# Removal of the debugging paths (early stop, tensor dumps) and unused names from the whole two-layer kernel builder

A Trainium2 kernel in raw Bass, reviewed for correctness before it was run.

## The reference

~~~python
import math
import jax, jax.numpy as jnp
from jax import lax
import numpy as np
D_MODEL = 1024
BATCH = 1
SEQ = 512
DEPTH = 2
CHUNK = 64
N_MIXERS = 4
MIX_WIDTH = D_MODEL
GROUP_WIDTH = MIX_WIDTH // N_MIXERS
N_HEADS = 4
HEAD_DIM = GROUP_WIDTH // N_HEADS
CONV_WIDTH = 4
GDN_DK = HEAD_DIM
GDN_DV = HEAD_DIM
DIFF_DH = HEAD_DIM // 2
DIFF_DV = HEAD_DIM
Q_BLOCK = 128
REL_BUCKETS = 32
REL_MAX_DIST = 128
RG_C = 8.0
RG_BLOCKS = N_HEADS
RG_BLOCK_W = GROUP_WIDTH // RG_BLOCKS
GLA_DK = HEAD_DIM // 2
GLA_DV = HEAD_DIM
GLA_RANK = 16
GLA_TAU = 16.0
D_FF = 2816
N_EXPERTS = 8
TOP_K = 2
D_FF_EXPERT = 3584
MOE_BLOCK = 128
N_DENSE = (DEPTH + 1) // 2
N_MOE = DEPTH // 2
EPS = 1e-6
SPLIT_SIZES = (
    N_HEADS * GDN_DK, N_HEADS * GDN_DK, N_HEADS * GDN_DV, N_HEADS * GDN_DV, N_HEADS, N_HEADS,
    N_HEADS * 2 * DIFF_DH, N_HEADS * 2 * DIFF_DH, N_HEADS * DIFF_DV,
    GROUP_WIDTH, GROUP_WIDTH,
    N_HEADS * GLA_DK, N_HEADS * GLA_DK, N_HEADS * GLA_DV, N_HEADS * GLA_DV, GLA_RANK,
)
D_IN = sum(SPLIT_SIZES)
SPLIT_POINTS = tuple(int(v) for v in np.cumsum(SPLIT_SIZES)[:-1])
GDN_CONV_CH = N_HEADS * (2 * GDN_DK + GDN_DV)
kernel_name = 'hybrid_parallel_heads_chunk_causal_encoder'
f32 = jnp.float32
def rmsnorm(x, g):
    xf = x.astype(f32)
    y = xf * lax.rsqrt(jnp.mean(xf * xf, axis=-1, keepdims=True) + EPS)
    return (y * g.astype(f32)).astype(x.dtype)
def l2norm(x):
    return x * lax.rsqrt(jnp.sum(x * x, axis=-1, keepdims=True) + EPS)
def causal_dwconv(x, w):
    S = x.shape[1]
    width = w.shape[0]
    xp = jnp.pad(x, ((0, 0), (width - 1, 0), (0, 0)))
    y = xp[:, 0:S] * w[0]
    for j in range(1, width):
        y = y + xp[:, j:j + S] * w[j]
    return y
def to_chunks(t):
    B, S, H, d = t.shape
    return t.reshape(B, S // CHUNK, CHUNK, H, d).transpose(0, 3, 1, 2, 4)
def from_chunks(t):
    B, H, N, C, d = t.shape
    return t.transpose(0, 2, 3, 1, 4).reshape(B, N * C, H, d)
def gated_deltanet(q, k, v, gate, beta_logit, alpha_in, conv_w, A_log, dt_bias, norm_g):
    B, S, _ = q.shape
    qkv = jax.nn.silu(causal_dwconv(jnp.concatenate([q, k, v], axis=-1), conv_w.astype(f32)))
    q, k, v = jnp.split(qkv, [N_HEADS * GDN_DK, 2 * N_HEADS * GDN_DK], axis=-1)
    q = l2norm(q.reshape(B, S, N_HEADS, GDN_DK)) * GDN_DK ** -0.5
    k = l2norm(k.reshape(B, S, N_HEADS, GDN_DK))
    v = v.reshape(B, S, N_HEADS, GDN_DV)
    beta = jax.nn.sigmoid(beta_logit)[..., None]
    g = (-jnp.exp(A_log.astype(f32)) * jax.nn.softplus(alpha_in + dt_bias.astype(f32)))[..., None]
    qc, kc, vc, bc = to_chunks(q), to_chunks(k), to_chunks(v), to_chunks(beta)
    G = jnp.cumsum(to_chunks(g)[..., 0], axis=-1)
    idx = jnp.arange(CHUNK)
    causal = idx[:, None] >= idx[None, :]
    strict = idx[:, None] > idx[None, :]
    gamma = jnp.exp(jnp.where(causal, G[..., :, None] - G[..., None, :], -jnp.inf))
    kb = kc * bc
    a_kk = jnp.where(strict, jnp.einsum('bhnid,bhnjd->bhnij', kb, kc) * gamma, 0.0)
    rhs = jnp.concatenate([vc * bc, kb * jnp.exp(G)[..., None]], axis=-1)
    sol = lax.linalg.triangular_solve(a_kk, rhs, left_side=True, lower=True, unit_diagonal=True)
    u, w = sol[..., :GDN_DV], sol[..., GDN_DV:]
    a_qk = jnp.einsum('bhnid,bhnjd->bhnij', qc, kc) * gamma
    qg = qc * jnp.exp(G)[..., None]
    g_last = G[..., -1]
    kd = kc * jnp.exp(g_last[..., None] - G)[..., None]
    dl = jnp.exp(g_last)
    def step(state, xs):
        u_, w_, qg_, aqk_, kd_, dl_ = xs
        v_new = u_ - jnp.einsum('bhck,bhkv->bhcv', w_, state)
        o = jnp.einsum('bhck,bhkv->bhcv', qg_, state) + jnp.einsum('bhij,bhjv->bhiv', aqk_, v_new)
        state = dl_[..., None, None] * state + jnp.einsum('bhck,bhcv->bhkv', kd_, v_new)
        return state, o
    xs = tuple(jnp.moveaxis(t, 2, 0) for t in (u, w, qg, a_qk, kd, dl))
    _, o = lax.scan(step, jnp.zeros((B, N_HEADS, GDN_DK, GDN_DV), f32), xs)
    o = from_chunks(jnp.moveaxis(o, 0, 2))
    o = rmsnorm(o, norm_g) * jax.nn.silu(gate.reshape(B, S, N_HEADS, GDN_DV))
    return o.reshape(B, S, N_HEADS * GDN_DV)
def t5_bucket(rel):
    nb = REL_BUCKETS // 2
    bucket = jnp.where(rel > 0, nb, 0)
    n = jnp.abs(rel)
    max_exact = nb // 2
    large = max_exact + (jnp.log(jnp.maximum(n, 1).astype(f32) / max_exact)
                         / math.log(REL_MAX_DIST / max_exact) * (nb - max_exact)).astype(jnp.int32)
    large = jnp.minimum(large, nb - 1)
    return bucket + jnp.where(n < max_exact, n, large)
def diff_attention(q, k, v, lam_vecs, lam_init, rel_bias, norm_g):
    B, S, _ = q.shape
    q = q.reshape(B, S, N_HEADS, 2, DIFF_DH) * DIFF_DH ** -0.5
    k = k.reshape(B, S, N_HEADS, 2, DIFF_DH)
    v = v.reshape(B, S, N_HEADS, DIFF_DV)
    lv = lam_vecs.astype(f32)
    lam = jnp.exp(jnp.sum(lv[0] * lv[1])) - jnp.exp(jnp.sum(lv[2] * lv[3])) + lam_init
    n_qb = S // Q_BLOCK
    qb = q.reshape(B, n_qb, Q_BLOCK, N_HEADS, 2, DIFF_DH).transpose(1, 0, 3, 4, 2, 5)
    kt = k.transpose(0, 2, 3, 1, 4)
    vt = v.transpose(0, 2, 1, 3)
    kpos = jnp.arange(S)
    table = rel_bias.astype(f32)
    def block(args):
        qblk, bi = args
        qpos = bi * Q_BLOCK + jnp.arange(Q_BLOCK)
        bias = table[t5_bucket(kpos[None, :] - qpos[:, None])].transpose(2, 0, 1)[:, None]
        mask = (kpos[None, :] // CHUNK) <= (qpos[:, None] // CHUNK)
        s = jnp.einsum('bhcqd,bhckd->bhcqk', qblk, kt) + bias
        p = jax.nn.softmax(jnp.where(mask, s, -jnp.inf), axis=-1)
        attn = p[:, :, 0] - lam * p[:, :, 1]
        return jnp.einsum('bhqk,bhkd->bhqd', attn, vt)
    o = lax.map(block, (qb, jnp.arange(n_qb)))
    o = o.transpose(1, 0, 3, 2, 4).reshape(B, S, N_HEADS, DIFF_DV)
    o = rmsnorm(o, norm_g) * (1.0 - lam_init)
    return o.reshape(B, S, N_HEADS * DIFF_DV)
def rglru_block(xb, gb, conv_w, conv_b, w_a, b_a, w_x, b_x, a_param):
    B, S, W = xb.shape
    xc = causal_dwconv(xb, conv_w.astype(f32)) + conv_b.astype(f32)
    xh = xc.reshape(B, S, RG_BLOCKS, RG_BLOCK_W)
    gate_a = jax.nn.sigmoid(jnp.einsum('bsnc,ncd->bsnd', xh, w_a.astype(f32)).reshape(B, S, W) + b_a)
    gate_x = jax.nn.sigmoid(jnp.einsum('bsnc,ncd->bsnd', xh, w_x.astype(f32)).reshape(B, S, W) + b_x)
    log_a = -RG_C * gate_a * jax.nn.softplus(a_param.astype(f32))
    a = jnp.exp(log_a)
    u = xc * gate_x * jnp.sqrt(-jnp.expm1(2.0 * log_a))
    def combine(lhs, rhs):
        return (lhs[0] * rhs[0], rhs[0] * lhs[1] + rhs[1])
    _, h = lax.associative_scan(combine, (a, u), axis=1)
    return h * jax.nn.gelu(gb)
def gla(q, k, v, r, lr, w_lr, b_lr, norm_g):
    B, S, _ = q.shape
    q = q.reshape(B, S, N_HEADS, GLA_DK) * GLA_DK ** -0.5
    k = k.reshape(B, S, N_HEADS, GLA_DK)
    v = v.reshape(B, S, N_HEADS, GLA_DV)
    log_alpha = jax.nn.log_sigmoid(lr @ w_lr.astype(f32) + b_lr.astype(f32)) / GLA_TAU
    log_alpha = log_alpha.reshape(B, S, N_HEADS, GLA_DK)
    qc, kc, vc = to_chunks(q), to_chunks(k), to_chunks(v)
    G = jnp.cumsum(to_chunks(log_alpha), axis=3)
    ref = G[:, :, :, CHUNK // 2:CHUNK // 2 + 1]
    idx = jnp.arange(CHUNK)
    causal = idx[:, None] >= idx[None, :]
    a_in = jnp.einsum('bhnid,bhnjd->bhnij', qc * jnp.exp(G - ref), kc * jnp.exp(ref - G))
    o_intra = jnp.einsum('bhnij,bhnjv->bhniv', jnp.where(causal, a_in, 0.0), vc)
    qg = qc * jnp.exp(G)
    g_last = G[:, :, :, -1]
    kd = kc * jnp.exp(g_last[:, :, :, None, :] - G)
    dl = jnp.exp(g_last)
    def step(state, xs):
        qg_, kd_, v_, dl_ = xs
        o = jnp.einsum('bhck,bhkv->bhcv', qg_, state)
        state = dl_[..., :, None] * state + jnp.einsum('bhck,bhcv->bhkv', kd_, v_)
        return state, o
    xs = tuple(jnp.moveaxis(t, 2, 0) for t in (qg, kd, vc, dl))
    _, o_inter = lax.scan(step, jnp.zeros((B, N_HEADS, GLA_DK, GLA_DV), f32), xs)
    o = from_chunks(o_intra + jnp.moveaxis(o_inter, 0, 2))
    o = rmsnorm(o, norm_g) * jax.nn.silu(r.reshape(B, S, N_HEADS, GLA_DV))
    return o.reshape(B, S, N_HEADS * GLA_DV)
def swiglu(h, w_gate, w_up, w_down):
    return (jax.nn.silu(h @ w_gate) * (h @ w_up)) @ w_down
def moe_swiglu(h, w_router, w_gate, w_up, w_down):
    B, S, D = h.shape
    T = B * S
    hf = h.reshape(T, D)
    logits = (hf @ w_router).astype(f32)
    top_logit, top_e = lax.top_k(logits, TOP_K)
    top_w = jax.nn.softmax(top_logit, axis=-1)
    n_assign = T * TOP_K
    flat_e = top_e.reshape(n_assign)
    order = jnp.argsort(flat_e)
    sorted_e = flat_e[order]
    counts = jnp.bincount(flat_e, length=N_EXPERTS)
    padded = (counts + MOE_BLOCK - 1) // MOE_BLOCK * MOE_BLOCK
    pad_end = jnp.cumsum(padded)
    pad_start = pad_end - padded
    grp_start = jnp.cumsum(counts) - counts
    dest = pad_start[sorted_e] + jnp.arange(n_assign) - grp_start[sorted_e]
    n_blocks = -(-n_assign // MOE_BLOCK) + N_EXPERTS
    n_slots = n_blocks * MOE_BLOCK
    slot_tok = jnp.zeros((n_slots,), jnp.int32).at[dest].set((order // TOP_K).astype(jnp.int32))
    slot_w = jnp.zeros((n_slots,), f32).at[dest].set(top_w.reshape(n_assign)[order])
    block_e = jnp.minimum(jnp.searchsorted(pad_end, jnp.arange(n_blocks) * MOE_BLOCK, side='right'),
                          N_EXPERTS - 1)
    xs = hf[slot_tok].reshape(n_blocks, MOE_BLOCK, D)
    def expert_block(args):
        xb, e = args
        return (jax.nn.silu(xb @ w_gate[e]) * (xb @ w_up[e])) @ w_down[e]
    ys = lax.map(expert_block, (xs, block_e)).reshape(n_slots, D)
    y = jnp.zeros((T, D), f32).at[slot_tok].add(ys.astype(f32) * slot_w[:, None])
    return y.astype(h.dtype).reshape(B, S, D)
def setup_inputs(seed: int = 0) -> dict:
    key = jax.random.key(seed)
    k = jax.random.split(key, 30)
    L = DEPTH
    def nrm(i, shape, scale):
        return jax.random.normal(k[i], shape, f32) * scale
    def gain(i, shape):
        return 1.0 + nrm(i, shape, 0.02)
    A_log = jnp.log(jax.random.uniform(k[4], (L, N_HEADS), f32, 1.0, 16.0))
    dt = jnp.exp(jax.random.uniform(k[5], (L, N_HEADS), f32, math.log(1e-3), math.log(1e-1)))
    dt_bias = dt + jnp.log(-jnp.expm1(-dt))
    sp = -0.5 * jnp.log(jax.random.uniform(k[16], (L, GROUP_WIDTH), f32, 0.81, 0.998))
    a_param = jnp.log(jnp.expm1(sp))
    return {
        'x': nrm(0, (BATCH, SEQ, D_MODEL), 1.0),
        'norm_mix': gain(1, (L, D_MODEL)),
        'w_in': nrm(2, (L, D_MODEL, D_IN), D_MODEL ** -0.5),
        'a_conv': nrm(3, (L, CONV_WIDTH, GDN_CONV_CH), CONV_WIDTH ** -0.5),
        'a_A_log': A_log,
        'a_dt_bias': dt_bias,
        'a_norm': gain(6, (L, GDN_DV)),
        'b_lambda': nrm(7, (L, 4, DIFF_DH), 0.1),
        'b_norm': gain(8, (L, DIFF_DV)),
        'rel_bias': nrm(9, (REL_BUCKETS, N_HEADS), 0.5),
        'c_conv_w': nrm(10, (L, CONV_WIDTH, GROUP_WIDTH), CONV_WIDTH ** -0.5),
        'c_conv_b': nrm(11, (L, GROUP_WIDTH), 0.02),
        'c_w_a': nrm(12, (L, RG_BLOCKS, RG_BLOCK_W, RG_BLOCK_W), RG_BLOCK_W ** -0.5),
        'c_b_a': nrm(13, (L, GROUP_WIDTH), 0.1),
        'c_w_x': nrm(14, (L, RG_BLOCKS, RG_BLOCK_W, RG_BLOCK_W), RG_BLOCK_W ** -0.5),
        'c_b_x': nrm(15, (L, GROUP_WIDTH), 0.1),
        'c_a_param': a_param,
        'd_w_lr': nrm(17, (L, GLA_RANK, N_HEADS * GLA_DK), GLA_RANK ** -0.5),
        'd_b_lr': nrm(18, (L, N_HEADS * GLA_DK), 0.1),
        'd_norm': gain(19, (L, GLA_DV)),
        'w_out': nrm(20, (L, MIX_WIDTH, D_MODEL), MIX_WIDTH ** -0.5),
        'norm_ffn': gain(21, (L, D_MODEL)),
        'ffn_w_gate': nrm(22, (N_DENSE, D_MODEL, D_FF), D_MODEL ** -0.5),
        'ffn_w_up': nrm(23, (N_DENSE, D_MODEL, D_FF), D_MODEL ** -0.5),
        'ffn_w_down': nrm(24, (N_DENSE, D_FF, D_MODEL), D_FF ** -0.5),
        'moe_router': nrm(25, (N_MOE, D_MODEL, N_EXPERTS), D_MODEL ** -0.5),
        'moe_w_gate': nrm(26, (N_MOE, N_EXPERTS, D_MODEL, D_FF_EXPERT), D_MODEL ** -0.5),
        'moe_w_up': nrm(27, (N_MOE, N_EXPERTS, D_MODEL, D_FF_EXPERT), D_MODEL ** -0.5),
        'moe_w_down': nrm(28, (N_MOE, N_EXPERTS, D_FF_EXPERT, D_MODEL), D_FF_EXPERT ** -0.5),
        'norm_final': gain(29, (D_MODEL,)),
    }
def reference(x, norm_mix, w_in, a_conv, a_A_log, a_dt_bias, a_norm, b_lambda, b_norm, rel_bias,
              c_conv_w, c_conv_b, c_w_a, c_b_a, c_w_x, c_b_x, c_a_param, d_w_lr, d_b_lr, d_norm,
              w_out, norm_ffn, ffn_w_gate, ffn_w_up, ffn_w_down, moe_router, moe_w_gate, moe_w_up,
              moe_w_down, norm_final):
    for l in range(DEPTH):
        h = rmsnorm(x, norm_mix[l])
        proj = (h @ w_in[l]).astype(f32)
        (qa, ka, va, ga, ba, aa, qb, kb, vb, xc, gc, qd, kd, vd, rd, lrd) = jnp.split(proj, SPLIT_POINTS, axis=-1)
        o_a = gated_deltanet(qa, ka, va, ga, ba, aa, a_conv[l], a_A_log[l], a_dt_bias[l], a_norm[l])
        lam_init = 0.8 - 0.6 * math.exp(-0.3 * l)
        o_b = diff_attention(qb, kb, vb, b_lambda[l], lam_init, rel_bias, b_norm[l])
        o_c = rglru_block(xc, gc, c_conv_w[l], c_conv_b[l], c_w_a[l], c_b_a[l], c_w_x[l], c_b_x[l], c_a_param[l])
        o_d = gla(qd, kd, vd, rd, lrd, d_w_lr[l], d_b_lr[l], d_norm[l])
        mix = jnp.concatenate([o_a, o_b, o_c, o_d], axis=-1).astype(x.dtype)
        x = x + mix @ w_out[l]
        h = rmsnorm(x, norm_ffn[l])
        if l % 2 == 0:
            x = x + swiglu(h, ffn_w_gate[l // 2], ffn_w_up[l // 2], ffn_w_down[l // 2])
        else:
            x = x + moe_swiglu(h, moe_router[l // 2], moe_w_gate[l // 2], moe_w_up[l // 2], moe_w_down[l // 2])
    return rmsnorm(x, norm_final)
_drawn_inputs = setup_inputs
def setup_inputs(seed=0):
    import zlib
    import numpy as np
    out = dict(_drawn_inputs(seed))
    spreads = {}
    factors = {'a_norm': 12.497,
     'c_b_a': 8.939,
     'd_norm': 13.339,
     'norm_final': 25.216,
     'b_norm': 4.516,
     'c_conv_b': 3.02,
     'c_b_x': 5.15,
     'norm_ffn': 3.789}
    for name, (base, spread) in spreads.items():
        noise = np.random.default_rng([zlib.crc32(name.encode()), seed]).standard_normal(out[name].shape)
        drawn = base * np.exp(spread * noise) if base else spread * noise
        out[name] = __import__('jax').numpy.asarray(drawn.astype(out[name].dtype))
    for name, factor in factors.items():
        out[name] = (out[name] * factor).astype(out[name].dtype)
    return out
~~~

## The kernel before

This version passed the check below.

Parts that the change does not touch are left out, as marked.

~~~python
import math
from contextlib import ExitStack
import numpy as np
import concourse.bass as bass
from concourse import mybir
from concourse.alu_op_type import AluOpType as ALU
F32 = mybir.dt.float32
F32R = mybir.dt.float32r
I32 = mybir.dt.int32
ACT = mybir.ActivationFunctionType
AX = mybir.AxisListType
P = 128
T = 512
NT = T // P
D = 1024
KD = D // P
L = 2
H = 4
HD = 64
CH = 64
NC = T // CH
EPS = 1e-6
NEG = -1e30
FF = 2816
FT = FF // P
NE = 8
FE = 3584
FTE = FE // P
CAP = 208
PASSES = -(-T // CAP)
SLOTS = [(0, 128), (128, CAP - 128)]
WIDTHS = [*range(P, CAP, 8), CAP]
NBANK = 8
CONSTS = [("ident", 128), ("onesblk", 128), ("causal", 128), ("neg", 128), ("levels", 6 * 128), ("blk_a", 256),
          ("blk_d", 256), ("scanmask", 512), ("before", 128), ("ones", 128), ("iota", 256), ("sel", 4 * 128),
          ("selp", 2 * 128), ("idx", 32)]
COFF = {}
# ... lines 38 to 41 left out
CW = _o
PARAMS = [("g_mix", 8), ("g_ffn", 8), ("a_conv", 24), ("c_conv", 8), ("c_cb", 2), ("c_ba", 2), ("c_bx", 2),
          ("c_ap", 2), ("d_bl", 1), ("a_g", 1), ("b_g", 1), ("d_g", 1), ("a_dt", 1), ("a_al", 1)]
POFF = {}
# ... lines 46 to 49 left out
PW = _o
TILES = [["xc0", "xc1", "gc0", "gc1"], ["sm", "qd", "kd", "rd0"], ["rd1", "k0", "k1", "q0"], "vv",
         ["q1", "v0", "v1", "ga0"], ["ga1", "qb0", "qb1", "kb0"], ["kb1"]]
CHUNKS = [n for load in TILES[:3] for n in load] + [("vv", v) for v in range(4)] + [n for load in TILES[4:] for n in load]
CHUNK_AT = [(3, n[1]) if isinstance(n, tuple) else next((i, t.index(n)) for i, t in enumerate(TILES) if n in t)
            for n in CHUNKS]
CONV_A = ["k0", "k1", "q0", "q1", "v0", "v1"]
LEVELS = 6
# ... lines 58 to 92 left out
PER_LAYER = {"conv_c": 2, "conv_a": 6, "silu_a": 6, "rg_loga": 2, "rg_a": 2, "rg_t": 2, "rg_r": 2, "rg_w": 2, "rg_q": 2,
# ... lines 94 to 96 left out
             "kq_n": 4, "a_prod": 4, "mask_lt": LEVELS * NT, "tt0": NT, "qg": 2, "a_state": NC, "neg_max": H * NT,
             "prob": 2 * H * NT, "attn": H * NT, "mix": KD}
class Banks:
    def __init__(self):
        self.count = [0] * NBANK
        self.next = 0
        self.uses = {}
    def take(self, *keys):
        for k in keys:
            b = self.next % NBANK
            self.next += 1
            self.count[b] += 1
            self.uses[k] = (b, self.count[b])
    def loop(self, keys, outer=None):
        per, place = [0] * NBANK, {}
        for i, k in enumerate(keys):
            b = i % NBANK
            per[b] += 1
            place[k] = (b, per[b])
        return place, per
def build(nc, a, out, debug=None):
    ctx = ExitStack()
    debug = debug or {}
    stop = debug.get("stop", "end")
    def sb(name, shape, dt=F32):
        return ctx.enter_context(nc.sbuf_tensor(name, shape, dt))
    sems = {}
    def sem(name):
        if name not in sems:
            sems[name] = ctx.enter_context(nc.semaphore(name))
        return sems[name]
    def of_layer(l, name, n):
        return PER_LAYER[name] * l + n
    def nth_norm(l, w):
        return 2 * l + (w == "f")
    ps = [ctx.enter_context(nc.psum_tensor(f"ps{b}", [P, 512], F32)) for b in range(NBANK)]
# ... lines 133 to 137 left out
    wlr = sb("wlr", [P, L, P])
    router = sb("router", [P, KD, NE])
    lam_in = sb("lam_in", [P, L, 4, 32])
    small = sb("small", [P, 480])
    n_int = sb("n_int", [P, 2 + NE], I32)
    X = sb("X", [P, NT, D])
    with ExitStack() as mixers:
        HT = mixers.enter_context(nc.sbuf_tensor("HT", [P, KD, T], F32))
        MIX = mixers.enter_context(nc.sbuf_tensor("MIX", [P, KD, T], F32))
        M = mixers.enter_context(nc.sbuf_tensor("M", [P, 19488], F32))
        REG = mixers.enter_context(nc.sbuf_tensor("REG", [P, 15360], F32))
    RING = REG[:, 0:12288].rearrange("p (a w) -> p a w", a=3)
    bias = REG[:, 12288:12288 + H * T].rearrange("p (h t) -> p h t", h=H)
    chunk_w = REG[:, 12288:15360].rearrange("p (s w) -> p s w", s=3)
    HTH = sb("HTH", [P, KD, T], F32R)
    HTL = sb("HTL", [P, KD, T], F32R)
    ACTR = sb("ACTR", [P, 2, 4, T], F32R)
    sb("plain", [P, 2048])
    GUR = sb("GUR", [P, 2, 2, 2048], F32R)
    DR = sb("DR", [P, 2, 2048], F32R)
    sb("plain_2", [P, 19488 - 18432 + 4096])
    CHR = sb("CHR", [P, 2, 2, 1024], F32R)
    HTP = sb("HTP", [P, KD, T], F32R)
    def C(name):
        o, w = COFF[name]
        return cst[:, o:o + w]
    def pcol(l, name, j=0, lo=0, hi=P):
        o, _ = POFF[name]
        return par[lo:hi, l, o + j:o + j + 1]
    def m(off, n, width=512):
        v = M[:, off:off + n * width]
        return v.rearrange("p (n w) -> p n w", n=n) if n > 1 else v
    ident = C("ident")
    TMP = 0
    qd, kd = m(6656, 1), m(7168, 1)
    srd = m(7680, 2)
    SQ = m(6656, 4)
    squares = {"d": [SQ[:, 0, :], SQ[:, 1, :]], "b": [SQ[:, 0, :], SQ[:, 1, :]], "a": [SQ[:, 2, :], SQ[:, 3, :]]}
    vv = m(8704, 4)
    sga = m(10752, 2)
    qkb = m(11776, 4)
    sm = m(13824, 1)
    ggc = m(14336, 2)
    PAD = m(15360, 8, 516)
    pads = {n: i for i, n in enumerate(["xc0", "xc1"] + CONV_A)}
    def pad(n):
# ... lines 184 to 197 left out
    TT = X[:, 2:4, :].rearrange("p a (b w) -> p (a b) w", w=512)
    AT = HT[:, 0:4, :]
    AQ = HT[:, 4:8, :]
# ... lines 201 to 209 left out
    KQ = X[:, 2:4, :].rearrange("p a (b w) -> p (a b) w", w=512)
    LT = [m(4096, 1), m(4608, 1)]
# ... lines 212 to 214 left out
    BG = pad("xc0")
# ... lines 216 to 221 left out
    XN = m(0, 4, 1024)
# ... lines 223 to 229 left out
    pt = HTL[:, 0:2, :]
    gfin = m(8192, 1, 1024)
    gu_w = RING[:, 0:2, :].rearrange("p a (b w) -> p (a b) w", w=2048)
    d_w = RING[:, 2, :].rearrange("p (a w) -> p a w", w=2048)
    ssq = small[:, 0:4]
    rst = small[:, 4:8]
    vtmp = small[:, 8:12]
    sp8 = small[:, 12:16].rearrange("p (l a) -> p l a", l=L)
    nA = small[:, 16:18]
    nlam = small[:, 18:20]
    su = small[:, 20:52]
    Gc = small[:, 52:68].rearrange("p (t h) -> p t h", t=4)
    ddl = small[:, 68:76]
    mx = small[:, 76:84].rearrange("p (t c) -> p t c", c=2)
    nmx = small[:, 84:92].rearrange("p (t c) -> p t c", c=2)
    rs = small[:, 92:100].rearrange("p (t c) -> p t c", c=2)
    rr = small[:, 100:108].rearrange("p (t c) -> p t c", c=2)
    def s48(o):
        return small[:, o:o + 32].rearrange("p (t e) -> p t e", t=4)
    lg, lg2, oh1, oh2, mtmp, gates, _, msk = (s48(112 + 32 * i) for i in range(8))
    places = small[:, 424:460].rearrange("p (t e) -> p t e", t=4)
    rank = places[:, :, 0:NE]
    m1, m2, e1, e2, w1, w2 = (small[:, 368 + 4 * i:372 + 4 * i] for i in range(6))
    cntb = small[:, 400:408]
    cmax = small[:, 408:409]
    rk = small[:, 412:416]
    gt = small[:, 416:420]
    toep = nc.dram_tensor("toep", (H, P, 640), F32, kind="Internal").ap()
    spill = nc.dram_tensor("x_spill", (T, D), F32, kind="Internal").ap()
    bk = Banks()
    ffn_place, ffn_per = bk.loop([(g, w) for g in range(2)
                                  for w in ["g0", "u0", "g1", "u1"] + [f"y{i}" for i in range(8)]])
    ffn_base = None
# ... lines 263 to 322 left out
    GT = FTE // 4
# ... lines 324 to 336 left out
    def moe_use(turn, key, part, trip=None):
# ... lines 338 to 343 left out
        b, k = epi_place[key]
        return b, turn * exp_per[b] + (moe_base[b] + pro_per[b] + GT * grp_per[b] + k)
    def claim(pe, u):
        b, n = u
        if not isinstance(n, int) or n > 1:
            pe.wait_ge(bank_free[b], n - 1)
        return ps[b]
# ... lines 351 to 356 left out
    NCHUNK = len(CHUNKS)
    ACT_CHUNKS = 14
# ... lines 359 to 371 left out
    def chunk_src(l, c):
        n, t = CHUNK_AT[c]
        return a["w_in"][l, n, :, 1024 * t:1024 * t + 1024]
    gu_full = [sem(f"gu_full{j}") for j in range(4)]
    d_full = [sem(f"d_full{j}") for j in range(2)]
    GU0 = FT // 4
    gu_before = [GU0 + 1, GU0 + 1, GU0, GU0]
    d_before = [GU0 + 1, GU0]
    chains = {}
    def link(eng, name):
        chains.setdefault(name, 0)
        s = sem(f"{name}_steps")
        def f(ins):
            chains[name] += 1
            ins.then_inc(s, 1)
            eng.wait_ge(s, chains[name])
        return f
    x_dram = a["x"].rearrange("b (t p) d -> p (b t) d", p=P)
    out_dram = out.rearrange("b (t p) d -> p (b t) d", p=P)
    spill_v = spill.rearrange("(t p) d -> p t d", p=P)
    dumps = debug.get("dumps", [])
    block = ctx.enter_context(nc.Block())
    @block.sync
    def _(sp):
        sp.dma_start(X[:], x_dram).then_inc(sem("x_in"), 16)
        sp.dma_start(cst[:], a["consts"]).then_inc(sem("consts_in"), 16)
        sp.dma_start(par[:], a["params"]).then_inc(sem("par_in"), 16)
        for c in range(3):
            sp.dma_start(chunk_w[:, c, :], chunk_src(0, c)).then_inc(chunk_full[c], 16)
        sp.dma_start(M[0:32, 0:640], a["onehot"]).then_inc(sem("rel_in"), 16)
        sp.dma_start(M[0:32, 640:644], a["rel_bias"]).then_inc(sem("rel_in"), 16)
        sp.dma_start(lam_in[:], a["lam"]).then_inc(sem("lam_in"), 16)
        sp.dma_start(gate_w[:], a["gate_w"]).then_inc(sem("gw_in"), 16)
# ... lines 405 to 408 left out
        for l in range(L):
# ... lines 410 to 412 left out
            for c in range(NCHUNK):
# ... lines 414 to 416 left out
                if c < 3:
                    sp.wait_ge(sem("mix"), of_layer(l - 1, "mix", KD))
                sp.wait_ge(sem("chunk_split"), k - 2)
                sp.dma_start(chunk_w[:, k % 3, :], chunk_src(l, c)).then_inc(chunk_full[k % 3], 16)
            filled(sp, use(("pj", l, "kb1")))
            for n in range(2):
                sp.dma_start(RING[:, 1 + n, :], a["w_out"][l, n]).then_inc(sem(f"w_out_full{n}"), 16)
            sp.wait_ge(sem("toep_out"), 16)
            for h in range(H):
                src = bass.AP(tensor=toep.tensor, offset=h * P * 640 + 127, ap=[[639, P], [1, T]])
                sp.dma_start(bias[:, h, :], src).then_inc(sem("bias_in"), 16)
            filled(sp, use(("u", l, 1)))
            filled(sp, use(("w", l, 1)))
            if l:
                sp.wait_ge(sem("spilled"), 16)
            sp.dma_start(X[:], x_dram if l == 0 else spill_v).then_inc(sem("x_back"), 16)
            if stop == f"mix{l}":
                break
            if l == 0:
                filled(sp, use(("ai", l, 1)))
                filled(sp, use(("an", l, 1)))
                for j in range(2):
                    sp.dma_start(gu_w[:, j, :], a["ffn_gu"][j]).then_inc(gu_full[j], 16)
            filled(sp, use(("wo", l, NT - 1, 1)))
            if l == 0:
                for j in range(2, 4):
                    sp.dma_start(gu_w[:, j, :], a["ffn_gu"][j]).then_inc(gu_full[j], 16)
                for g in range(2):
                    sp.dma_start(d_w[:, g, :].rearrange("p (f w) -> p f w", f=2),
                                 a["ffn_d"][2 * g:2 * g + 2].rearrange("f p w -> p f w")).then_inc(d_full[g], 16)
                with sp.Fori(1, FT // 4) as i:
                    for g in range(2):
                        for f in range(2):
                            j = 2 * g + f
                            sp.wait_ge(sem("gu_split"), i * 4 + (j - 3))
                            sp.dma_start(gu_w[:, j, :], a["ffn_gu"][4 * i + j]).then_inc(gu_full[j], 16)
                        sp.wait_ge(sem("d_split"), i * 2 + (g - 1))
                        sp.dma_start(d_w[:, g, :].rearrange("p (f w) -> p f w", f=2),
                                     a["ffn_d"][bass.ds(4 * i + 2 * g, 2)].rearrange("f p w -> p f w")).then_inc(d_full[g], 16)
                for f in range(2):
                    sp.wait_ge(sem("gu_split"), FT - 5 + f)
                    sp.dma_start(gu_w[:, f, :], a["ffn_gu"][FT - 2 + f]).then_inc(gu_full[f], 16)
                sp.wait_ge(sem("d_split"), FT // 2 - 2)
                sp.dma_start(d_w[:, 0, :].rearrange("p (f w) -> p f w", f=2),
                             a["ffn_d"][FT - 2:FT].rearrange("f p w -> p f w")).then_inc(d_full[0], 16)
                if stop == "ffn0":
                    break
        if stop == "end":
            sp.wait_ge(sem("counted"), 1)
            n_max = sp.value_load(n_int[0:1, 0:1], min_val=0, max_val=T)
            with sp.Fori(0, PASSES) as p:
                with sp.If(n_max > p * CAP):
                    with sp.Fori(0, NE) as e:
                        turn = p * NE + e
                        with sp.Fori(0, GT) as i:
                            for g in range(2):
                                for f in range(2):
                                    j = 2 * g + f
                                    sp.wait_ge(sem("sg_read"), (turn * GT + i) * 4 + (j + 3))
                                    sp.dma_start(gu_w[:, j, :], a["moe_gu"][e, 4 * i + j]).then_inc(gu_full[j], 16)
                                sp.wait_ge(sem("d_read"), (turn * GT + i) * 2 + (g + 1))
                                sp.dma_start(d_w[:, g, :].rearrange("p (f w) -> p f w", f=2),
                                             a["moe_d"][e, bass.ds(4 * i + 2 * g, 2)].rearrange("f p w -> p f w")).then_inc(d_full[g], 16)
            sp.wait_ge(sem("moe_done"), 1)
            sp.dma_start(gfin, a["g_final"]).then_inc(sem("gfin_in"), 16)
            for i in range(NT):
                sp.wait_ge(sem("final"), i + 1)
                sp.dma_start(out_dram[:, i, :], X[:, i, :]).then_inc(sem("out_done"), 16)
            sp.wait_ge(sem("out_done"), 16 * NT)
        else:
            sp.wait_ge(sem("dve_end"), 1)
            sp.wait_ge(sem("act_end"), 1)
        for name, ap in dumps:
            sp.dma_start(a[name], ap({"MIX": MIX, "X": X, "HT": HT, "M": M, "small": small})).then_inc(sem("dumped"), 16)
        if dumps:
            sp.wait_ge(sem("dumped"), 16 * len(dumps))
    @block.tensor
    def _(pe):
        mm = nc.tensor.matmul
        def done(ins, u):
            ins.then_inc(bank_full[u[0]], 1)
        def norm_t(l, w, src):
            for i in range(NT):
                pe.wait_ge(sem("xn"), NT * nth_norm(l, w) + i + 1)
                for d in range(KD):
                    u = use(("nT", l, w, d))
                    bank = claim(pe, u) if i == 0 else ps[u[0]]
                    ins = nc.tensor.transpose(bank[:, i * P:(i + 1) * P], src[:, i, d * P:(d + 1) * P], ident)
# ... lines 505 to 784 left out
        def scan_and_attend(l):
            for n in ("qb0", "qb1", "kb0", "kb1"):
                evacuated(pe, use(("pj", l, n)))
            for n in range(H * NT):
# ... lines 789 to 800 left out
                if n % 2:
                    if n == 1:
                        pe.wait_ge(sem("mix"), of_layer(l, "mix", 4))
                        pe.wait_ge(sem("w_out_full1"), 16 * (l + 1))
                    out_part(l, "wc", n // 4, n // 2 % 2)
# ... lines 806 to 823 left out
        def out_proj(l):
            pe.wait_ge(sem("w_out_full0"), 16 * (l + 1))
            pe.wait_ge(sem("mix"), of_layer(l, "mix", 6))
            for i in range(2):
                for n in range(2):
                    out_part(l, "wo", i, n, range(2))
            pe.wait_ge(sem("mix"), of_layer(l, "mix", KD))
            for i in range(NT):
                for n in range(2):
# ... lines 833 to 843 left out
        def ffn_down(g, us, n_act):
            w = DR[:].rearrange("p v (f c) -> p v f c", f=2)
            for q in range(0, 8, 4):
                for f in range(2):
                    if q == 0:
                        pe.wait_ge(sem("act_split"), n_act + f)
                    for y in range(q, q + 4):
# ... lines 851 to 855 left out
                        if f:
                            done(ins, us[y])
        def ffn(l):
            with pe.Fori(0, FT // 4) as i:
                for g in range(2):
# ... lines 861 to 902 left out
        def expert(turn, width):
# ... lines 904 to 909 left out
            with pe.Fori(0, GT) as i:
# ... lines 911 to 913 left out
                for g in range(2):
                    for f in range(2):
                        j = 2 * g + f
                        pe.wait_ge(gu_full[j], load * 16 + (16 * gu_before[j] + 16))
                        w = gu_w[:, j, :].rearrange("p (s k c) -> p s k c", s=2, k=KD)
                        u = moe_use(turn, (g, f"gu{f}"), "grp", i)
# ... lines 920 to 924 left out
                        done(ins, u)
                    pe.wait_ge(d_full[g], load * 16 + (16 * d_before[g] + 16))
                    w = d_w[:, g, :].rearrange("p (f c) -> p f c", f=2)
                    us = [moe_use(turn, (g, f"y{y}"), "grp", i) for y in range(4)]
# ... lines 929 to 962 left out
        def by_width(n, p, products, widths=WIDTHS):
            if len(widths) == 1:
                products(widths[0])
                return
            with pe.If(n > p * CAP + widths[0]):
                by_width(n, p, products, widths[1:])
            with pe.Else():
                products(widths[0])
        def experts():
            pe.wait_ge(sem("counted"), 1)
            n_max = pe.value_load(n_int[0:1, 0:1], min_val=0, max_val=T)
            with pe.Fori(0, PASSES) as p:
                with pe.If(n_max > p * CAP):
                    n_first = pe.value_load(n_int[0:1, 1:2], min_val=0, max_val=T)
                    by_width(n_first, p, lambda width: gather(p * NE, width))
                    with pe.Fori(0, NE) as e:
                        turn = p * NE + e
                        n_e = pe.value_load(n_int[0:1, bass.ds(e + 1, 1)], min_val=0, max_val=T)
                        by_width(n_e, p, lambda width: expert(turn, width))
                        with pe.If(e < NE - 1):
                            n_next = pe.value_load(n_int[0:1, bass.ds(e + 2, 1)], min_val=0, max_val=T)
                            by_width(n_next, p, lambda width: gather(turn + 1, width))
                        by_width(n_e, p, lambda width: scatter(turn, width))
        pe.wait_ge(sem("consts_in"), 16)
        for l in range(L):
            norm_t(l, "m", X)
            if l == 0:
                setup()
            project(l)
            gdn(l)
            gdn_scan(l)
            scan_and_attend(l)
            if stop == f"mix{l}":
                return
            out_proj(l)
            norm_t(l, "f", XN)
            if l == 0:
                ffn(l)
                if stop == "ffn0":
                    return
            else:
                route()
        experts()
    @block.scalar
    def _(act):
        fn = nc.scalar.activation
        step = link(act, "act")
        def free(ins, u):
            ins.then_inc(bank_free[u[0]], 1)
        def inverse_root(dst, tmp, src, scale, signal):
            step(fn(tmp, src, ACT.Ln, scale=scale, bias=EPS))
            fn(dst, tmp, ACT.Exp, scale=-0.5).then_inc(signal, 1)
# ... lines 1015 to 1018 left out
        def norm(l, w):
# ... lines 1020 to 1042 left out
            for d in range(0, KD, 2):
                u = use(("nT", l, w, d))
                free(fn(HT[:, d, :], filled(act, u)[:], ACT.Identity,
                        scale=pcol(l, "g_mix" if w == "m" else "g_ffn", d)), u)
        def setup():
# ... lines 1048 to 1070 left out
        def silus(l):
            for k, n in enumerate(CONV_A):
                act.wait_ge(sem("conv_a"), of_layer(l, "conv_a", k + 1))
                fn(pad(n), MIX[:, [0, 1, 2, 3, 6, 7][k], :], ACT.Silu).then_inc(sem("silu_a"), 1)
        def rglru(l):
            for w, dst in (("a", rga), ("x", rgx)):
# ... lines 1077 to 1209 left out
        def gu_high(k, free_use):
            i, j = k
            act.wait_ge(gu_full[j % 4], (i + j // 4) * 16 + 16)
            act.wait_ge(bank_full[free_use[0]], free_use[1])
            fn(GUR[:, j % 2, 0, :], gu_w[:, j % 4, :], ACT.Copy).then_inc(sem("gu_high"), 1)
        def d_high(full, g, free_use):
            act.wait_ge(d_full[g], full)
            act.wait_ge(bank_full[free_use[0]], free_use[1])
            fn(DR[:, 0, :], d_w[:, g, :], ACT.Copy).then_inc(sem("d_high"), 1)
        def ffn(l):
            with act.Fori(0, FT // 4) as i:
                for g in range(2):
# ... lines 1222 to 1241 left out
        def gathered(turn):
            for k in range(4):
                u = moe_use(turn, ("x", k), "pro")
                bank = filled(act, u)
                for q in range(2):
                    ins = fn(xet[:, 2 * k + q, 0:CAP], bank[:, 256 * q:256 * q + CAP], ACT.Identity,
                             scale=pcol(1, "g_ffn", 2 * k + q))
                free(ins, u)
        def experts():
            act.wait_ge(sem("counted"), 1)
            n_max = act.value_load(n_int[0:1, 0:1], min_val=0, max_val=T)
            with act.Fori(0, PASSES) as p:
                with act.If(n_max > p * CAP):
                    gathered(p * NE)
                    with act.Fori(0, NE) as e:
                        turn_ = p * NE + e
                        for s, (lo, n) in enumerate(SLOTS):
                            u = moe_use(turn_, ("pt", s), "pro")
                            free(fn(pt[0:n, s, :], filled(act, u)[0:n, :], ACT.Copy), u)
                        with act.Fori(0, GT) as i:
                            for g in range(2):
                                for f in range(2):
                                    u = moe_use(turn_, (g, f"gu{f}"), "grp", i)
                                    act.wait_ge(sem("sg_read"), (turn_ * GT + i) * 4 + (2 * g + f + 5))
                                    fn(sgb[:, f, 0:CAP], filled(act, u)[:, 0:CAP], ACT.Silu).then_inc(sem("esilu"), 1)
                        for k in range(4):
                            s, half = k // 2, k % 2
                            n = SLOTS[s][1]
                            u = moe_use(turn_, ("yt", k), "epi")
                            fn(yeh[0:n, s, half * 512:(half + 1) * 512], filled(act, u)[0:n, :],
                               ACT.Copy).then_inc(sem("ye_high"), 1)
                        with act.If(e < NE - 1):
                            gathered(turn_ + 1)
            act.wait_ge(sem("moe_done"), 1)
            for i in range(NT):
                fn(junk, X[:, i, :], ACT.Square, accum_out=ssq[:, i:i + 1]).then_inc(sem("ssq_end"), 1)
                act.wait_ge(sem("ssq_end"), i + 1)
            inverse_root(rst, vtmp, ssq, 1.0 / D, sem("rstd_end"))
        for l in range(L):
            norm(l, "m")
            if l == 0:
                setup()
            project(l)
            gdn(l)
            gdn_scan(l)
            scan_and_attend(l)
            if stop == f"mix{l}":
                act.sem_inc(sem("act_end"), 1)
                return
            if l == 0:
                act.wait_ge(sem("mix"), KD)
                gu_high((0, 0), use(("ob", l, H - 1)))
            norm(l, "f")
            if l == 0:
                ffn(l)
                if stop == "ffn0":
                    act.sem_inc(sem("act_end"), 1)
                    return
            else:
                route()
        experts()
    @block.gpsimd
    def _(pool):
        lv = C("levels").rearrange("p (n w) -> p n w", n=LEVELS)
        idb = ident[:, None, :].to_broadcast([P, H, P])
        for l in range(L):
            pool.wait_ge(sem("consts_in"), 16)
            if l:
                filled(pool, use(("f", "y7")))
            nc.gpsimd.memset(PAD[:, :, 0:3], 0.0).then_inc(sem("pads"), 1)
# ... lines 1312 to 1323 left out
            for n in range(LEVELS):
                for t in range(NT):
                    k = n * NT + t
                    if k >= 2:
                        pn, pt_ = (n, t - 2) if t > 1 else (n - 1, t + 2)
                        filled(pool, use(("p", l, pn, pt_)))
                        if n == 0 or (n == 1 and t < 2):
                            pool.wait_ge(sem("tt0"), of_layer(l, "tt0", k - 1))
                    lt = LT[t % 2].rearrange("p (h w) -> p h w", h=H)
                    nc.gpsimd.tensor_tensor(lt, AT[:, :, t * P:(t + 1) * P],
                                            lv[:, n, None, :].to_broadcast([P, H, P]), ALU.mult).then_inc(sem("mask_lt"), 1)
                    if n == 0:
                        pool.wait_ge(sem("mask_lt"), of_layer(l, "mask_lt", k + 1))
                        nc.gpsimd.tensor_tensor(TT[:, t, :].rearrange("p (h w) -> p h w", h=H), idb, lt,
                                                ALU.subtract).then_inc(sem("tt0"), 1)
            if stop in (f"mix{l}", f"ffn{l}"):
                return
    @block.vector
    def _(dve):
        v = nc.vector
        step = link(dve, "dve")
        def free(ins, u):
            ins.then_inc(bank_free[u[0]], 1)
        def norm(l, w, src, dst):
            if w == "m" and l:
                dve.wait_ge(sem("spilled"), 16)
            for i in range(NT):
                dve.wait_ge(sem("rstd"), 2 * nth_norm(l, w) + (1 if i < NT - 1 else 2))
                v.tensor_scalar(dst[:, i, :], src[:, i, :], rst[:, i:i + 1], None, ALU.mult).then_inc(sem("xn"), 1)
# ... lines 1353 to 1362 left out
            for d in range(1, KD, 2):
                u = use(("nT", l, w, d))
                free(v.tensor_scalar(HT[:, d, :], filled(dve, u)[:], pcol(l, "g_mix" if w == "m" else "g_ffn", d), None, ALU.mult), u)
        def setup():
            dve.wait_ge(sem("consts_in"), 16)
# ... lines 1368 to 1371 left out
            for k in range(2):
                evacuated(dve, use(("bias", k)))
            dve.sem_inc(sem("rel_rows"), 2)
            dve.wait_ge(sem("par_in"), 16)
            dve.wait_ge(sem("lam_in"), 16)
# ... lines 1377 to 1435 left out
        def rglru(l):
# ... lines 1437 to 1444 left out
            for p in range(2):
# ... lines 1446 to 1449 left out
                evacuated(dve, use(("pj", l, f"gc{p}")))
                v.tensor_tensor(MIX[:, 4 + p, :], rga[p], ggc[:, p, :], ALU.mult).then_inc(sem("mix"), 1)
        def head_norm(l, who, base, g, gatebuf, const=None):
            for p in range(2):
# ... lines 1454 to 1458 left out
                else:
                    ins = v.scalar_tensor_tensor(o, o, pcol(l, g), gatebuf[:, p, :], ALU.mult, ALU.mult)
                ins.then_inc(sem("mix"), 1)
                dve.wait_ge(sem("mix"), of_layer(l, "mix", mixed[0] + p + 1))
            mixed[0] += 2
        mixed = [0]
        def chunks(ap):
            return ap.rearrange("p (c w) -> p c w", c=NC)
        def at_token(ap, t):
            return chunks(ap)[:, :, t:t + 1].to_broadcast([P, NC, CH])
        def gla_decay(l):
# ... lines 1470 to 1685 left out
        def add_part(l, key, i, n):
            if (key, i, n) == ("wc", 0, 0):
                dve.wait_ge(sem("x_back"), 16 * (l + 1))
            u = use((key, l, i, n))
            xs = X[:, i, n * 512:(n + 1) * 512]
# ... lines 1691 to 1701 left out
        def gu_low(k):
            i, j = k
            dve.wait_ge(sem("gu_high"), i * 4 + (j + 1))
            ffn_low(GUR[:, j % 2, 1, :], GUR[:, j % 2, 0, :], gu_w[:, j % 4, :]).then_inc(sem("gu_split"), 1)
        def activate(i, g, f, ug, uu_):
            k = 2 * g + f
# ... lines 1708 to 1720 left out
        def d_low(n, g):
            dve.wait_ge(sem("d_high"), n)
            ffn_low(DR[:, 1, :], DR[:, 0, :], d_w[:, g, :]).then_inc(sem("d_split"), 1)
        def ffn(l):
            dve.sem_inc(sem("sg_free"), 2)
            with dve.Fori(0, FT // 4) as i:
# ... lines 1727 to 1747 left out
        def route():
# ... lines 1749 to 1779 left out
            step(v.tensor_copy(n_int[:, 1:9], cntb))
            v.tensor_copy(n_int[:, 0:1], cmax).then_inc(sem("counted"), 1)
        def onehots(column, before):
            v.tensor_copy(rk, column.rearrange("p t o -> p (t o)")).then_inc(sem("rank_col"), 1)
# ... lines 1784 to 1787 left out
        def experts():
            dve.wait_ge(sem("counted"), 1)
            n_max = dve.value_load(n_int[0:1, 0:1], min_val=0, max_val=T)
            dve.sem_inc(sem("sg_read"), 6)
            dve.sem_inc(sem("d_read"), 2)
            dve.sem_inc(sem("passed"), 1)
            v.memset(yt[:, :, 0:CAP], 0.0).then_inc(sem("yt_zero"), 1)
            with dve.Fori(0, PASSES) as p:
                with dve.If(n_max > p * CAP):
                    dve.wait_ge(sem("passed"), p + 1)
                    onehots(rank[:, :, 0:1], p * NE)
                    with dve.Fori(0, NE) as e:
                        turn = p * NE + e
                        v.tensor_copy(gt, gates[:, :, bass.ds(e, 1)].rearrange("p t o -> p (t o)")).then_inc(sem("gate_col"), 1)
                        with dve.Fori(0, GT) as i:
                            load = turn * GT + i
                            for g in range(2):
                                for f in range(2):
                                    k = 2 * g + f
                                    u = moe_use(turn, (g, f"gu{f}"), "grp", i)
                                    dve.wait_ge(sem("esilu"), load * 4 + (k + 1))
                                    v.tensor_tensor(actb[:, k, 0:CAP], filled(dve, u)[:, 256:256 + CAP], sgb[:, f, 0:CAP],
                                                    ALU.mult).then_inc(sem("eact_ready"), 1)
                                    dve.wait_ge(sem("eact_ready"), load * 4 + (k + 1))
                                    dve.sem_inc(sem("sg_read"), 1)
                                    dve.sem_inc(bank_free[u[0]], 1)
                                dve.wait_ge(sem("yt_zero"), turn + 1)
                                for y in range(4):
                                    u = moe_use(turn, (g, f"y{y}"), "grp", i)
                                    d = yt[:, 2 * y:2 * y + 2, 0:CAP]
                                    free(v.tensor_tensor(d, d, filled(dve, u)[:].rearrange("p (q w) -> p q w", q=2)[:, :, 0:CAP],
                                                         ALU.add), u)
                                for y in range(4):
                                    evacuated(dve, moe_use(turn, (g, f"y{y}"), "grp", i))
                                dve.sem_inc(sem("d_read"), 1)
                        with dve.If(e < NE - 1):
                            onehots(places[:, :, bass.ds(e + 1, 1)], turn + 1)
                        for k in range(4):
                            s, half = k // 2, k % 2
# ... lines 1827 to 1838 left out
                        for k in range(4, 8):
                            evacuated(dve, moe_use(turn, ("o", k), "epi"))
                        v.memset(yt[:, :, 0:CAP], 0.0).then_inc(sem("yt_zero"), 1)
                    v.tensor_scalar(rank, rank, -float(CAP), None, ALU.add).then_inc(sem("passed"), 1)
            dve.sem_inc(sem("moe_done"), 1)
        def final():
            dve.wait_ge(sem("gfin_in"), 16)
            for i in range(NT):
                dve.wait_ge(sem("rstd_end"), 1)
                v.scalar_tensor_tensor(X[:, i, :], X[:, i, :], rst[:, i:i + 1], gfin, ALU.mult, ALU.mult).then_inc(sem("final"), 1)
        for l in range(L):
            norm(l, "m", X, X)
            if l == 0:
                setup()
            project(l)
            gdn(l)
            gdn_scan(l)
            scan_and_attend(l)
            if stop == f"mix{l}":
                dve.wait_ge(sem("x_back"), 16 * (l + 1))
                dve.sem_inc(sem("dve_end"), 1)
                return
            if l == 0:
                gu_low((0, 0))
            residual(l)
            norm(l, "f", X, XN)
            if l == 0:
                ffn(l)
                if stop == "ffn0":
                    dve.sem_inc(sem("dve_end"), 1)
                    return
            else:
                route()
        experts()
        final()
    ctx.close()
def lay_out(i):
    w = i["w_in"]
    cut = np.cumsum([0, 256, 256, 256, 256, 4, 4, 256, 256, 256, 256, 256, 128, 128, 256, 256, 16])
    part = {n: (int(cut[k]), int(cut[k + 1])) for k, n in enumerate(
        ["q", "k", "v", "ga", "be", "al", "qb", "kb", "vb", "xc", "gc", "qd", "kd", "vd", "rd", "lr"])}
    tiled = np.zeros((L, len(TILES), P, 4, KD, P), np.float32)
    def rows(x):
        return x.reshape(KD, P, -1).transpose(1, 0, 2)
# ... lines 1883 to 1940 left out
def kernel(**inputs):
# ... lines 1942 to 1945 left out
    aps = {n: nc.dram_tensor(f"in_{n}", v.shape, F32, kind="ExternalInput").ap() for n, v in arrays.items()}
    out = nc.dram_tensor("out", (1, T, D), F32, kind="ExternalOutput").ap()
# ... lines 1948 to 1951 left out
~~~

## The change

The change strips development scaffolding from the builder. The `debug` argument, the `stop` points in all five engine programs and the dump DMAs go, along with the unused `outer` parameter, `TMP` and the `ddl` view. The sync program's expert loads and output stores, formerly under `if stop == "end":`, become unconditional. The production instruction stream is meant to stay exactly as it was.

~~~diff
--- before.py
+++ after.py
@@ -106,19 +106,17 @@
             b = self.next % NBANK
             self.next += 1
             self.count[b] += 1
             self.uses[k] = (b, self.count[b])
-    def loop(self, keys, outer=None):
+    def loop(self, keys):
         per, place = [0] * NBANK, {}
         for i, k in enumerate(keys):
             b = i % NBANK
             per[b] += 1
             place[k] = (b, per[b])
         return place, per
-def build(nc, a, out, debug=None):
+def build(nc, a, out):
     ctx = ExitStack()
-    debug = debug or {}
-    stop = debug.get("stop", "end")
     def sb(name, shape, dt=F32):
         return ctx.enter_context(nc.sbuf_tensor(name, shape, dt))
     sems = {}
     def sem(name):
@@ -167,9 +165,8 @@
     def m(off, n, width=512):
         v = M[:, off:off + n * width]
         return v.rearrange("p (n w) -> p n w", n=n) if n > 1 else v
     ident = C("ident")
-    TMP = 0
     qd, kd = m(6656, 1), m(7168, 1)
     srd = m(7680, 2)
     SQ = m(6656, 4)
     squares = {"d": [SQ[:, 0, :], SQ[:, 1, :]], "b": [SQ[:, 0, :], SQ[:, 1, :]], "a": [SQ[:, 2, :], SQ[:, 3, :]]}
@@ -238,9 +235,8 @@
     nA = small[:, 16:18]
     nlam = small[:, 18:20]
     su = small[:, 20:52]
     Gc = small[:, 52:68].rearrange("p (t h) -> p t h", t=4)
-    ddl = small[:, 68:76]
     mx = small[:, 76:84].rearrange("p (t c) -> p t c", c=2)
     nmx = small[:, 84:92].rearrange("p (t c) -> p t c", c=2)
     rs = small[:, 92:100].rearrange("p (t c) -> p t c", c=2)
     rr = small[:, 100:108].rearrange("p (t c) -> p t c", c=2)
@@ -388,9 +384,8 @@
         return f
     x_dram = a["x"].rearrange("b (t p) d -> p (b t) d", p=P)
     out_dram = out.rearrange("b (t p) d -> p (b t) d", p=P)
     spill_v = spill.rearrange("(t p) d -> p t d", p=P)
-    dumps = debug.get("dumps", [])
     block = ctx.enter_context(nc.Block())
     @block.sync
     def _(sp):
         sp.dma_start(X[:], x_dram).then_inc(sem("x_in"), 16)
@@ -429,10 +424,8 @@
             filled(sp, use(("w", l, 1)))
             if l:
                 sp.wait_ge(sem("spilled"), 16)
             sp.dma_start(X[:], x_dram if l == 0 else spill_v).then_inc(sem("x_back"), 16)
-            if stop == f"mix{l}":
-                break
             if l == 0:
                 filled(sp, use(("ai", l, 1)))
                 filled(sp, use(("an", l, 1)))
                 for j in range(2):
@@ -458,39 +451,29 @@
                     sp.dma_start(gu_w[:, f, :], a["ffn_gu"][FT - 2 + f]).then_inc(gu_full[f], 16)
                 sp.wait_ge(sem("d_split"), FT // 2 - 2)
                 sp.dma_start(d_w[:, 0, :].rearrange("p (f w) -> p f w", f=2),
                              a["ffn_d"][FT - 2:FT].rearrange("f p w -> p f w")).then_inc(d_full[0], 16)
-                if stop == "ffn0":
-                    break
-        if stop == "end":
-            sp.wait_ge(sem("counted"), 1)
-            n_max = sp.value_load(n_int[0:1, 0:1], min_val=0, max_val=T)
-            with sp.Fori(0, PASSES) as p:
-                with sp.If(n_max > p * CAP):
-                    with sp.Fori(0, NE) as e:
-                        turn = p * NE + e
-                        with sp.Fori(0, GT) as i:
-                            for g in range(2):
-                                for f in range(2):
-                                    j = 2 * g + f
-                                    sp.wait_ge(sem("sg_read"), (turn * GT + i) * 4 + (j + 3))
-                                    sp.dma_start(gu_w[:, j, :], a["moe_gu"][e, 4 * i + j]).then_inc(gu_full[j], 16)
-                                sp.wait_ge(sem("d_read"), (turn * GT + i) * 2 + (g + 1))
-                                sp.dma_start(d_w[:, g, :].rearrange("p (f w) -> p f w", f=2),
-                                             a["moe_d"][e, bass.ds(4 * i + 2 * g, 2)].rearrange("f p w -> p f w")).then_inc(d_full[g], 16)
-            sp.wait_ge(sem("moe_done"), 1)
-            sp.dma_start(gfin, a["g_final"]).then_inc(sem("gfin_in"), 16)
-            for i in range(NT):
-                sp.wait_ge(sem("final"), i + 1)
-                sp.dma_start(out_dram[:, i, :], X[:, i, :]).then_inc(sem("out_done"), 16)
-            sp.wait_ge(sem("out_done"), 16 * NT)
-        else:
-            sp.wait_ge(sem("dve_end"), 1)
-            sp.wait_ge(sem("act_end"), 1)
-        for name, ap in dumps:
-            sp.dma_start(a[name], ap({"MIX": MIX, "X": X, "HT": HT, "M": M, "small": small})).then_inc(sem("dumped"), 16)
-        if dumps:
-            sp.wait_ge(sem("dumped"), 16 * len(dumps))
+        sp.wait_ge(sem("counted"), 1)
+        n_max = sp.value_load(n_int[0:1, 0:1], min_val=0, max_val=T)
+        with sp.Fori(0, PASSES) as p:
+            with sp.If(n_max > p * CAP):
+                with sp.Fori(0, NE) as e:
+                    turn = p * NE + e
+                    with sp.Fori(0, GT) as i:
+                        for g in range(2):
+                            for f in range(2):
+                                j = 2 * g + f
+                                sp.wait_ge(sem("sg_read"), (turn * GT + i) * 4 + (j + 3))
+                                sp.dma_start(gu_w[:, j, :], a["moe_gu"][e, 4 * i + j]).then_inc(gu_full[j], 16)
+                            sp.wait_ge(sem("d_read"), (turn * GT + i) * 2 + (g + 1))
+                            sp.dma_start(d_w[:, g, :].rearrange("p (f w) -> p f w", f=2),
+                                         a["moe_d"][e, bass.ds(4 * i + 2 * g, 2)].rearrange("f p w -> p f w")).then_inc(d_full[g], 16)
+        sp.wait_ge(sem("moe_done"), 1)
+        sp.dma_start(gfin, a["g_final"]).then_inc(sem("gfin_in"), 16)
+        for i in range(NT):
+            sp.wait_ge(sem("final"), i + 1)
+            sp.dma_start(out_dram[:, i, :], X[:, i, :]).then_inc(sem("out_done"), 16)
+        sp.wait_ge(sem("out_done"), 16 * NT)
     @block.tensor
     def _(pe):
         mm = nc.tensor.matmul
         def done(ins, u):
@@ -991,16 +974,12 @@
             project(l)
             gdn(l)
             gdn_scan(l)
             scan_and_attend(l)
-            if stop == f"mix{l}":
-                return
             out_proj(l)
             norm_t(l, "f", XN)
             if l == 0:
                 ffn(l)
-                if stop == "ffn0":
-                    return
             else:
                 route()
         experts()
     @block.scalar
@@ -1284,20 +1263,14 @@
             project(l)
             gdn(l)
             gdn_scan(l)
             scan_and_attend(l)
-            if stop == f"mix{l}":
-                act.sem_inc(sem("act_end"), 1)
-                return
             if l == 0:
                 act.wait_ge(sem("mix"), KD)
                 gu_high((0, 0), use(("ob", l, H - 1)))
             norm(l, "f")
             if l == 0:
                 ffn(l)
-                if stop == "ffn0":
-                    act.sem_inc(sem("act_end"), 1)
-                    return
             else:
                 route()
         experts()
     @block.gpsimd
@@ -1335,10 +1308,8 @@
                     if n == 0:
                         pool.wait_ge(sem("mask_lt"), of_layer(l, "mask_lt", k + 1))
                         nc.gpsimd.tensor_tensor(TT[:, t, :].rearrange("p (h w) -> p h w", h=H), idb, lt,
                                                 ALU.subtract).then_inc(sem("tt0"), 1)
-            if stop in (f"mix{l}", f"ffn{l}"):
-                return
     @block.vector
     def _(dve):
         v = nc.vector
         step = link(dve, "dve")
@@ -1853,21 +1824,14 @@
             project(l)
             gdn(l)
             gdn_scan(l)
             scan_and_attend(l)
-            if stop == f"mix{l}":
-                dve.wait_ge(sem("x_back"), 16 * (l + 1))
-                dve.sem_inc(sem("dve_end"), 1)
-                return
             if l == 0:
                 gu_low((0, 0))
             residual(l)
             norm(l, "f", X, XN)
             if l == 0:
                 ffn(l)
-                if stop == "ffn0":
-                    dve.sem_inc(sem("dve_end"), 1)
-                    return
             else:
                 route()
         experts()
         final()
~~~

## The check

The check is the build for the chip, then a run in the instruction-level simulator with its race detector on. The run must end, and the outputs must be finite and agree with the reference within bounds. The ways it can end:

A. it passes
B. a data race: two accesses to the same memory (SBUF, PSUM or DRAM) that nothing orders, a PSUM bank conflict among them
C. a semaphore race: a wait that different increments can meet, or an increment or clear that is not ordered with a wait and can change what the wait sees
D. deadlock or hang: instructions wait on each other for ever, whether the build finds the cycle, the simulator stops, or the run times out
E. NaN or inf turns up in an output or on the way
F. wrong values: finite, but they differ from the reference by more than the check allows
G. a read of memory that was never written or still holds another tile's data, or an access out of bounds
H. the build refuses the kernel: no space, an operand or instruction that the hardware rules do not allow, or a check of the builder such as low-precision accumulation
I. the chip stops the program with an error

## The review, before the run

The earlier version passed. The question is therefore whether the new source builds and emits the same instructions, semaphores and addresses on the production path.

**Control flow with the default.** Before, `debug or {}` gave `stop = "end"` and `dumps = []`. None of `mix0`, `mix1`, `ffn0` or `ffn1` equals `"end"`, so every removed `break` and `return` was dead. The removed `dve.wait_ge(sem("x_back"), ...)` and the `act_end` and `dve_end` increments sat inside those branches, the waits on `act_end` and `dve_end` in the `else` of `if stop == "end":`, and none of them was emitted. The only condition that held was `if stop == "end":`, and its body is kept, one level shallower.

**The dedented sync block.** Compared line by line, the nesting is unchanged: `Fori(0, PASSES)`, `If(n_max > p * CAP)`, `Fori(0, NE)`, `Fori(0, GT)`, then `g` and `f`. The `d_read` wait and the `d_w` load stay inside `g` and outside `f`. `moe_done`, `gfin` and the four stores stay outside the dynamic loops. The block follows the Python `for l in range(L)`, so it is emitted once.

**Counts in that block.**
- `sg_read` starts with `sem_inc(sem("sg_read"), 6)`. The first trip's loads wait for 3, 4, 5 and 6, so all four may start. The next trip waits for 7 to 10, met by the four increments per group trip.
- `d_read` starts at 2. The first waits are 1 and 2, the next 3 and 4, against two increments per trip.
- Dense loads per `gu_full`: slots 0 and 1 get 1 + 4 + 1 = 6, and slots 2 and 3 get 1 + 4 = 5. This matches `gu_before` with `GU0 = 22 // 4 = 5`.
- `d_full` gets 6 and 5, matching `d_before`. No dense load was dropped with the neighbouring `break`.
- `out_done` gets 4 × 16 = 64, against the wait for `16 * NT`.

**Semaphore allocation.** `sem(name)` creates a semaphore on first use. `dumped`, `dve_end` and `act_end` were named only in dead code or over an empty list, so the set and creation order are unchanged.

**Memory layout.** `TMP = 0` is an integer and `ddl` only a view of `small[:, 68:76]`. Neither allocates, and `small` keeps its 480 columns. No `sb(...)` call, PSUM tensor or DRAM tensor moved, so aliasing among `M`, `REG`, `RING`, `HTH` and the expert buffers is as before.

**PSUM bank bookkeeping.** `Banks.loop` never read `outer`, so placement and per-bank counts are the same. The visible caller passes only a list.

**Other engines.** PE still runs `out_proj` and `norm_t` after `scan_and_attend`. ACT keeps the layer-0 `gu_high((0, 0), ...)`, and DVE keeps `gu_low((0, 0))` and `residual`. GpSimd loses only a trailing conditional return. No wait or increment around `bank_free`, `bank_full`, `x_back`, `xn` or `mix` changed.

**Numerics and initialisation.** No operand, dtype, scale or memset changes. Both `yt` memsets and the `PAD` memset remain. The live path has no new read or lost write.

**Least trusted place.** Names may survive in omitted lines. A use of `ddl` in the GLA code, `TMP` in a buffer view, `stop` or `debug` in a helper, an `outer=` argument in the MoE bank setup, or a fourth argument to `build` in `kernel` would raise a Python error at build. `ddl` is the most plausible: eight columns fit one GLA decay per chunk. Against that, `at_token` already gives a per-chunk broadcast, every visible `M` offset is a literal, and visible `loop` use is positional. The removals reach all engine programs consistently, which suggests a search for the names. The omitted text prevents complete closure, but no visible line refers to a removed name.

A race, deadlock or wrong value would need a different emitted stream, and the diff shows none.

Chances: A 95%, B 0.5%, C 0.5%, D 0.5%, E 0.2%, F 0.5%, G 0.3%, H 2.3%, I 0.2%.

Forecast: A

## The result

The version passed the check.

## Why

The change holds because everything removed was inert when the builder ran with its default, and everything kept has the same place relative to the loops as before.

**The dead branches.** `stop = debug.get("stop", "end")` gave `"end"`. The removed tests of `stop` other than `if stop == "end":` compared it with `f"mix{l}"`, `f"ffn{l}"` and `"ffn0"`, none of which equals it. No instruction came from those bodies. `act_end`, `dve_end` and `dumped` had no live increment or wait, and `sem(name)` allocates only when called, so removing them takes nothing from the live set.

**The sync block.** This is the riskiest edit, because `if stop == "end":` was live and its body moved left by one level.
- It still follows the Python loop `for l in range(L)`, so it is emitted once, after the layer-1 loads.
- A slip that left it inside that loop would hang. At the end of iteration 0, SP would wait on `counted`. DVE raises `counted` in `route()` of layer 1, which needs layer-1 weight chunks that SP issues only in its next iteration (not run).
- Keeping the bare `break` of `ffn0` without its `if` would also lose the layer-1 loads (not run).
- Keeping the old `else` body, with waits on `dve_end` and `act_end`, would wait on semaphores that nothing raises any more (not run).

**Reuse of the weight slots.** DVE seeds `sg_read` with 6. In the first group trip SP waits for `j + 3`, that is 3 to 6. In the second it waits for 7 to 10, which DVE's four increments per trip supply. `d_read` starts at 2, with waits for 1 and 2, then 3 and 4, against two increments per trip. The down-weight loads depend on the `d_read` wait and the `d_w` load staying under `g` and outside `f`, as they do. One level deeper, each group would load its down weights twice and `d_full` would outrun the count PE waits on (not run).

**Carry-over from the dense layer.** `FT // 4` is 5. Slots 0 and 1 take 1 + 4 + 1 = 6 loads, and slots 2 and 3 take 1 + 4 = 5, which equals `gu_before`. `d_full` takes 6 and 5, which equals `d_before`. The tail load stood directly above a removed `break` and is still there. Without it, the dense tail would lack its down weights, and `d_full[0]` would be one load short of what later waits assume, such as PE's first expert wait for 16 × 7 (not run).

**Names.** `TMP` was an integer and `ddl` a view, so no allocation moved. `loop` ends its signature at `keys`, and the visible call passes one list. The pass shows that no built line still needed a removed name.

**What is not settled.** No run compares the two instruction streams. `PASSES` is 3 and later passes run only if `n_max > p * CAP`, so the pass does not say how many were simulated. The left-out lines are covered only by the build and the result.

## On a chip

For this change in particular, the code gives no reason for the two versions to behave differently on a chip, but no chip run is shown.

## The review in hindsight

The review chose the right letter. The deciding step was to evaluate `stop` at its default and find that `if stop == "end":` was the only live condition among those removed, then to check the dedented block level by level. The counts for `sg_read`, `d_read`, `gu_full` and `d_full` confirmed that no load or wait had gone with its neighbour.

Its least trusted place, a surviving use of a removed name in a left-out line, was the right residual doubt. It put that under H at a small chance, and the build settled it. The reason offered for `ddl` as the likeliest survivor, that its eight columns fit one GLA decay per chunk, was a guess from the width and not evidence. The review did not let it move the forecast.

One gap is small. The review says the block "is emitted once" without saying what a second emission would do. The hang through `counted` would have shown why that placement matters most.

## What to carry to other kernels

When scaffolding is removed from a builder that emits per-engine programs, evaluate every removed condition at its production default and separate dead bodies from any live body that must stay. Check that a dedented block keeps its place relative to both Python loops and device loops, since the first decide how often it is emitted and the second how often it runs. Recount semaphore totals that carry over from one phase to the next, especially for loads that stand beside a deleted `break` or `return`. Search for each deleted name, because a view or integer that allocates nothing can still be referred to elsewhere.
